# A change to a kernel

A Trainium2 kernel in Tile. Each change is traced through the code before it is run; then its result is given, and at the end why.

## The inputs

From the reference program:

~~~python
D_MODEL = 2048
BATCH = 1
SEQ = 256
DEPTH = 1
HEAD_DIM = 128
N_HEADS_A = 6
N_HEADS_B = 6
N_HEADS_C = 4
W_A = N_HEADS_A * HEAD_DIM
W_B = N_HEADS_B * HEAD_DIM
W_C = N_HEADS_C * HEAD_DIM
Q_RANK_A = 512
KV_RANK_A = 256
N_IDX_HEADS = 16
IDX_DIM = 64
TOPK_A_MAX = 256
MOBA_BLOCK = 256
MOBA_TOPK = 3
N_MEM = 256
N_ALIBI = N_HEADS_A + N_HEADS_B
N_GROUPS = 4
EXPERTS_PER_GROUP = 8
N_EXPERTS = N_GROUPS * EXPERTS_PER_GROUP
TOPK_IN_GROUP = 2
D_EXPERT = 512
Q_BLOCK = 128
ALPHA = (2 * DEPTH) ** 0.25
BETA = (8 * DEPTH) ** -0.25
NORM_EPS = 1e-5
NEG = -1e30
kernel_name = 'hybrid_dsa_moba_mem_hmoe_deepnorm'
~~~

The reference program's inputs, by name, type and shape:

~~~text
x: float32 [1, 256, 2048]
mem: float32 [1, 256, 2048]
w_mem_kv: float32 [2048, 1024]
w_in: float32 [1, 2048, 3664]
g_cq: float32 [1, 512]
g_ckv: float32 [1, 256]
g_kidx: float32 [1, 64]
b_kidx: float32 [1, 64]
w_uq: float32 [1, 512, 768]
w_uqi: float32 [1, 512, 1024]
w_ukv: float32 [1, 256, 1536]
w_up_a: float32 [1, 768, 2048]
w_up_b: float32 [1, 768, 2048]
w_up_c: float32 [1, 512, 2048]
w_gate: float32 [1, 2048, 6144]
b_gate: float32 [1, 6144]
w_o: float32 [1, 2048, 2048]
ln1_g: float32 [1, 2048]
ln1_b: float32 [1, 2048]
w_grp: float32 [1, 2048, 4]
b_grp: float32 [1, 4]
w_rt: float32 [1, 2048, 32]
b_rt: float32 [1, 32]
w1: float32 [1, 32, 2048, 512]
w3: float32 [1, 32, 2048, 512]
w2: float32 [1, 32, 512, 2048]
ln2_g: float32 [1, 2048]
ln2_b: float32 [1, 2048]
~~~

## The kernel

This version passes the check below. Parts that the changes do not touch are left out, as marked.

~~~python
from contextlib import ExitStack
import concourse.bass as bass
import concourse.tile as tile
from concourse import mybir
from concourse.masks import make_identity
from concourse._compat import with_exitstack
F32 = mybir.dt.float32
F32R = mybir.dt.float32r
BF16 = mybir.dt.bfloat16
I32 = mybir.dt.int32
U32 = mybir.dt.uint32
AF = mybir.ActivationFunctionType
ALU = mybir.AluOpType
AX = mybir.AxisListType
PSUM = bass.MemoryType.PSUM
P = 128
D = 2048
T = 256
NKT = D // P
HD = 128
HA, HB, HC = 6, 6, 4
NIH, IDIM = 16, 64
NM = 256
TOPK = T // 4
NG, EPG = 4, 8
NE = NG * EPG
DE = 512
SLOT = 32
NQ = NE // 4
ALPHA = 2.0 ** 0.25
EPS = 1e-5
BIG = 1e30
ISC = HD ** -0.5
SLOPES = [2.0 ** (-8.0 * i / (HA + HB)) for i in range(1, HA + HB + 1)]
W2D = 2 * D
NSK = 3
HALVES = 9, 11, 15
NW, NL = 36, 40
PRE = 2 * (NSK + 1)
WOL = (3, 9, 14, 20, 25, 31, 37, 43, 48, 53)
XL = (1, 5, 12, 18, 22)
KW = (6, 6, 6, 10, 4, 12)
SP, LATE = 3, 3
@with_exitstack
def hybrid_trunk(ctx: ExitStack, tc: tile.TileContext, xp, xT, memT, w_mem_kv, w_in, gq, gkv, g_kidx, b_kidx,
# ... lines 46 to 48 left out
    cst = ctx.enter_context(tc.tile_pool(name="cst", bufs=1))
    keep = ctx.enter_context(tc.tile_pool(name="keep", bufs=1))
    ident = cst.tile([P, P], F32, name="ident")
    make_identity(nc, ident)
    io = cst.tile([P, SLOT + 1], F32, name="io")
    nc.gpsimd.iota(io, pattern=[[1, SLOT + 1]], base=0, channel_multiplier=0, allow_small_or_imprecise_dtypes=True)
    io32, io1 = io[:, :SLOT], io[:, 1:]
    tri = cst.tile([P, P], BF16, name="tri")
    ones = cst.tile([P, P], BF16, name="ones")
    nc.vector.memset(ones, 1.0)
    nhalf = cst.tile([P, 1], F32, name="nhalf")
    nc.vector.memset(nhalf, -0.5)
    wb = ctx.enter_context(tc.tile_pool(name="wb", bufs=1))
    stt = wb.tile([P, 6 * 512], F32, name="stt")
    ph1 = ExitStack()
    cs1 = ph1.enter_context(tc.tile_pool(name="cs1", bufs=1, side="right"))
    gq_s = cs1.tile([P, 4], F32, name="gq_s")
    gkv_s = cs1.tile([P, 2], F32, name="gkv_s")
    bgd = ctx.enter_context(tc.tile_pool(name="drm", bufs=1, space=bass.MemoryType.DRAM)).tile([48, P], F32, name="bgd")
    g1p = cst.tile([P, NKT], F32, name="g1p")
    b1p = cst.tile([P, NKT], F32, name="b1p")
    g1n = cst.tile([P, NKT], F32, name="g1n")
    b1n = cst.tile([P, NKT], F32, name="b1n")
    wgr = cs1.tile([P, NKT, NW], F32, name="wgr")
    gw_s, bw_s = (cst.tile([P, NW], F32, name=n) for n in ("gw_s", "bw_s"))
    red = cs1.tile([P, 2, NW], F32, name="red")
    onf = cs1.tile([P, 1], F32, name="onf")
    def load_consts():
# ... lines 77 to 81 left out
        def turn():
            tp = pa.tile([P, 512], F32, name="bgt", tag="pa")
            nc.tensor.transpose(tp[:48, :P], bg_s, ident)
            nc.scalar.copy(bg_t, tp[:48, :P])
            nc.sync.dma_start(bgd, bg_t)
        later.append((20, turn))
# ... lines 88 to 92 left out
    def rsqrt_eps(pool, dst, src, scale, tag):
        t = pool.tile([P, 1], F32, name=f"re_{tag}", tag="re")
        nc.vector.tensor_scalar(t, src, scale, EPS, ALU.mult, ALU.add)
        nc.gpsimd.tensor_tensor(dst, t, nhalf, ALU.pow)
    wsp = ph1.enter_context(tc.tile_pool(name="wsp", bufs=3, side="right"))
    xms = [ExitStack(), ExitStack()]
    xmb, xma = (x.enter_context(tc.tile_pool(name=n, bufs=2, side="right")) for x, n in zip(xms[::-1], ("xmb", "xma")))
    k2 = ctx.enter_context(tc.tile_pool(name="k2", bufs=1))
    slots = [k2.tile([P, W2D], F32, name=f"wk{i}") for i in range(NSK)]
    mos = ExitStack()
    g8 = mos.enter_context(tc.tile_pool(name="g8", bufs=6))
    mo = mos.enter_context(tc.tile_pool(name="mo", bufs=4))
    wks = ExitStack()
    wk = wks.enter_context(tc.tile_pool(name="wk", bufs=2))
    ps1 = ExitStack()
    pj = ps1.enter_context(tc.tile_pool(name="pj", bufs=4, space=PSUM))
    pa = ps1.enter_context(tc.tile_pool(name="pa", bufs=3, space=PSUM))
    class Ring:
        def __init__(self, t, o, n, w):
            self.v, self.i = [t[:, o + k * w:o + (k + 1) * w] for k in range(n)], -1
        def __call__(self):
            self.i += 1
            return self.v[self.i % len(self.v)]
# ... lines 116 to 122 left out
        def __init__(self, H, L, per):
            self.Ht, self.Lt, self.per = H, L, per
        def H(self, kt, a=0, b=T):
            return self.Ht[kt // self.per][:, kt % self.per, a:b]
        def L(self, kt, a=0, b=T):
            return self.Lt[kt // self.per][:, kt % self.per, a:b]
    def split(h, l, src):
        nc.scalar.copy(h, src)
        nc.vector.tensor_tensor(l, src, h.bitcast(F32), ALU.subtract)
    def act_tiles(pool, nm):
        ts = [q.tile([P, 8, T], F32R, name=f"{nm}{n}", tag="a") for q, n in zip(pool, ("H0", "L0", "H1", "L1"))]
        return Act(ts[0::2], ts[1::2], 8)
    stg = Ring(stt, 0, 6, 512)
    def load_part(a, src, kt, n, nm, st=None):
        if st is None:
            st = stg()[:, :n * T].rearrange("p (k t) -> p k t", t=T)
        nc.sync.dma_start(st, src[:, kt:kt + n, :])
        o = kt % 8
        split(a.Ht[kt // 8][:, o:o + n, :], a.Lt[kt // 8][:, o:o + n, :], st)
    units = []
    R = {}
    def proj(src, c0, n, act, nkt, kind, evac, last=False, k0=0):
        state = {}
        kp = 2 if n == 256 else 1
        nu = nkt // kp
        for u in range(nu):
            def ld(u=u):
                st = state["s", u] = stg()
                R["ld"] = nc.sync.dma_start(st[:, :kp * n].rearrange("p (k n) -> p k n", k=kp),
                                  src[(k0 + u * kp) * P:(k0 + (u + 1) * kp) * P, c0:c0 + n].rearrange("(k p) n -> p k n", p=P))
            def sp(u=u):
                wh, wl = (wsp.tile([P, 512], F32R, name=t, tag=t) for t in ("wh", "wl"))
                split(wh[:, :kp * n], wl[:, :kp * n], state.pop(("s", u))[:, :kp * n])
                state[u] = (wh, wl)
            def mm(u=u, cs=(0, 1)):
                if u == 0:
                    state["ps"] = [pj.tile([P, 512], F32, name=f"ps{h}", tag="ps") for h in range(2 if kind == "S" or n > 256 else 1)]
                ps = state["ps"]
                a = act()
                for k in range(kp):
                    wh, wl = (t[:, k * n:(k + 1) * n] for t in state[u])
                    kt = k0 + u * kp + k
                    st_, sp_ = kt == k0, kt == k0 + nkt - 1
                    if kind == "W":
                        for b in range(n // P):
                            o = ps[b // 2][:, b % 2 * T:b % 2 * T + T]
                            hb, lb = wh[:, b * P:(b + 1) * P], wl[:, b * P:(b + 1) * P]
                            nc.tensor.matmul(o, hb, a.H(kt), start=st_ and b % 2 == 0, stop=False,
                                             skip_group_check=True)
                            nc.tensor.matmul(o, hb, a.L(kt), start=False, stop=False, skip_group_check=True)
                            nc.tensor.matmul(o, lb, a.H(kt), start=False, stop=sp_, skip_group_check=True)
                    else:
# ... lines 175 to 180 left out
            def run(u=u):
                mm(u, (0,) if last and u >= nu - 3 else (0, 1))
                if u < nu - 1:
                    return
                if not last:
                    return evac(state["ps"])
                evac(state["ps"], (0,))
                mm(u - 2, (1,))
                mm(u - 1, (1,))
                logit_step(len(WO) - 1, 0)
                mm(u, (1,))
                R["fin"] = state["ps"][1]
            units.append((ld, sp, run))
    def proj_cols(src, c0, ncols, act, nkt, kind, evac):
        for o in range(0, ncols, 512):
            n = min(512, ncols - o)
            proj(src, c0 + o, n, act, nkt, kind, lambda ps, o=o, n=n: evac(ps, o, n))
    A = {}
    A["x"] = act_tiles((xma, xma, xmb, xmb), "x")
    xst = [mo.tile([P, 8, T], F32, name=f"xst{i}", tag="a") for i in range(2)]
    X = lambda: A["x"]
    cqL = g8.tile([P, 8, T], F32R, name="cqL", tag="g")
    ckL = g8.tile([P, 8, T], F32R, name="ckL", tag="g")
# ... lines 204 to 206 left out
    wi = wk.tile([P, 2, NIH], F32, name="wi", bufs=1)
    bgb = wk.tile([P, 512], F32, name="bgb", bufs=1)
    bg_s = wk.tile([P, 48], F32, name="bg_s", bufs=1)
    bg_t = wk.tile([48, P], F32, name="bg_t", bufs=1)
    later = []
    def latent(ps, c, n, a, gs, nm):
        sq = t512()
        ss = wk.tile([P, 1], F32, name=f"ss_{nm}", tag="ss")
        nc.scalar.activation(sq[:, :n], ps, AF.Square, accum_out=ss)
        rs = wk.tile([P, 1], F32, name=f"rs_{nm}", tag="rs")
# ... lines 217 to 219 left out
        def rest():
            tp = pa.tile([P, 4, P], F32, name=f"tp_{nm}", tag="pa")
            kn = n // P
            for k in range(kn):
                nc.tensor.transpose(tp[:, k, :], cn[:, k * P:(k + 1) * P], ident)
            cg = t512().rearrange("p (k t) -> p k t", t=P)
            nc.vector.tensor_tensor(cg[:, :kn], tp[:, :kn], gs.unsqueeze(2).to_broadcast([P, kn, P]), ALU.mult)
            split(a.Ht[0][:, 0:kn, c * P:(c + 1) * P], a.Lt[0][:, 0:kn, c * P:(c + 1) * P], cg[:, :kn])
        later.append((10, rest))
    def ev_cq(ps):
        for c in range(2):
            latent(ps[c], c, 512, A["cq"], gq_s, f"cq{c}")
    def ev_ckv(ps):
        for c in range(2):
            st = wk.tile([P, 6], F32, name=f"kst{c}", tag="kst")
            mv = wk.tile([P, 2], F32, name=f"kmv{c}", tag="kmv")
            nc.vector.bn_stats(st, ps[c][:, 256:320])
            nc.vector.bn_aggr(mv, st)
            rs = wk.tile([P, 1], F32, name=f"krs{c}", tag="rs")
# ... lines 239 to 245 left out
            def rest(c=c, kc=kc):
                tp = pa.tile([P, 512], F32, name=f"ktp{c}", tag="pa")
                nc.tensor.transpose(tp[:, :P], kc.rearrange("p a b -> p (a b)"), ident)
                nc.scalar.copy(kiT[:, c * P:(c + 1) * P], tp[:, :P])
            later.append((10, rest))
            latent(ps[c][:, :256], c, 256, A["ckv"], gkv_s, f"kv{c}")
    proj(w_in, 0, 512, X, NKT, "S", ev_cq)
    proj(w_in, 512, 336, X, NKT, "S", ev_ckv)
    mkv = g8.tile([P, 8, T], F32, name="mkv", tag="g")
    mk = mkv[:, 0:4]
    mv_ = mkv[:, 4:8].rearrange("p (c a) b -> p c (a b)", c=2)
    def blk_evac(dst, scale=None):
        def ev(ps, o, n):
            for b in range(0, n // P, 2):
                d = dst(o // P + b)
                s = ps[b // 2].rearrange("p (k t) -> p k t", k=2)
                if (b // 2) % 2 == 0:
                    nc.scalar.mul(d, s, 1.0 if scale is None else scale)
                else:
                    nc.vector.tensor_scalar(d, s, 1.0 if scale is None else scale, None, ALU.mult)
        return ev
    def tok_evac(dst):
        def ev(ps, o, n):
            nc.scalar.copy(dst[:, 0, o:o + n], ps[0][:, :n])
            nc.vector.tensor_copy(dst[:, 1, o:o + n], ps[1][:, :n])
        return ev
    qct = g8.tile([P, 8, T], F32, name="qct", tag="g")
    proj_cols(w_in, 3152, 512, X, NKT, "W", blk_evac(lambda b: qct[:, b:b + 2], ISC))
    M = lambda: A["m"]
    proj(w_mem_kv, 0, 512, M, NKT, "W", lambda ps: blk_evac(lambda b: mk[:, b:b + 2])(ps, 0, 512))
    proj(w_mem_kv, 512, 512, M, NKT, "S", lambda ps: tok_evac(mv_)(ps, 0, 512))
    slots.append(keep.tile([P, W2D], F32, name="wkk"))
    qa, ka = (slots[3][:, h * D:(h + 1) * D].rearrange("p (k t) -> p k t", t=T) for h in range(2))
    va = va_[:, 0:6].rearrange("p (c a) b -> p c (a b)", c=2)
    CQ, CKV = (lambda: A["cq"]), (lambda: A["ckv"])
# ... lines 281 to 285 left out
    qb = g8.tile([P, 8, T], F32, name="qb", tag="g")
    kb = g8.tile([P, 8, T], F32, name="kb", tag="g")
# ... lines 288 to 294 left out
    def mk_vb():
        t = g8.tile([P, 8, T], F32, name="vb", tag="g")
        vbt["v"] = t[:, 0:6].rearrange("p (c a) b -> p c (a b)", c=2)
# ... lines 298 to 302 left out
    def by_chunk(t):
        return t.rearrange("p (c a) b -> p c (a b)", c=2)
    def gate_evac(ps, o, late):
        t = by_chunk(gt[o // 1024])
        for c in range(2):
            d = t[:, c, o % 1024:o % 1024 + 512]
            nc.vector.tensor_tensor(d, ps[c], bgb, ALU.add)
            if late:
                nc.scalar.activation(d, d, AF.Sigmoid)
    def load_bias(o):
        nc.sync.dma_start(bgb, bgd[o // P:o // P + 4, :].rearrange("a b -> (a b)").partition_broadcast(P))
    def gate_sigmoid(k, b):
        t = gt[k][:, 2 * b:2 * b + 2].rearrange("p k t -> p (k t)")
        nc.scalar.activation(t, t, AF.Sigmoid)
    GO = [0, 2, 4, 1, 3, 5]
# ... lines 318 to 321 left out
    O = {}
    mg = {}
    class OAct:
        def __init__(self, b0):
            self.b0 = b0
        def H(self, kt, a=0, b=T):
            return O["a"].H(self.b0 + kt, a, b)
        def L(self, kt, a=0, b=T):
            return O["a"].L(self.b0 + kt, a, b)
    def up_evac(br, s):
        def gslice(b):
            return by_chunk(gt[b * 2 + s // 2])[:, :, (s % 2) * 512:(s % 2) * 512 + 512]
        def turned(c):
            g0, m, o = gslice(0), mg["a"], (s % 2) * 4
            tp = pa.tile([P, 4, P], F32, name=f"mt{s}{c}", tag="pa")
            for k in range(4):
                nc.tensor.transpose(tp[:, k, :], g0[:, c, k * P:(k + 1) * P], ident)
            cs = slice(c * P, (c + 1) * P)
            split(m.Ht[s // 2][:, o:o + 4, cs], m.Lt[s // 2][:, o:o + 4, cs], tp)
        def ev(ps):
            g = gslice(br)
            for c in range(2):
                nc.vector.tensor_tensor(g[:, c], ps[c], g[:, c], ALU.mult)
            if br:
                g0 = gslice(0)
                nc.vector.tensor_tensor(g0, g0, g, ALU.add)
                if br == 2:
                    for c in range(2):
                        later.append((2 + c, lambda c=c: turned(c)))
# ... lines 351 to 355 left out
    WO = [(0, 512, 0), (512, 512, 4), (1024, 512, 8), (1536, 256, 12), (1792, 256, 14)]
    def load_x(i):
        o, w, kt = WO[i]
        for c in range(2):
            nc.sync.dma_start(x1p[c][:, kt:kt + w // P], xp[c * P:(c + 1) * P, kt:kt + w // P, :])
# ... lines 361 to 380 left out
    V = tc.keep_in_program_order
    def residual_sum(i, c, ps, half):
        _, w, kt = WO[i]
        nj = w // P
        a = x1p[c][:, kt:kt + nj]
        return nc.vector.scalar_tensor_tensor(a, a, 1.0 if half else ALPHA,
                                              ps[:, :w].rearrange("t (p j) -> t j p", j=nj), ALU.mult, ALU.add)
    def row_stats(c, k):
        return nc.vector.bn_stats(R["st"][:, c, k // 2, :], x1p[c][:, k:k + 2].rearrange("t j p -> t (j p)"))
    def last_steps(c, ps):
        V(residual_sum(len(WO) - 1, c, ps, 1))
        yield
        V(row_stats(c, NKT - 2))
        yield
        V(nc.vector.bn_aggr(mv1[:, c], R["st"][:, c]))
        yield
        V(nc.vector.tensor_scalar(re1[:, c:c + 1], mv1[:, c, 1:2], 1.0, EPS, ALU.mult, ALU.add))
        V(nc.gpsimd.tensor_tensor(rs1[:, c:c + 1], re1[:, c:c + 1], nhalf, ALU.pow))
        yield
        V(nc.vector.tensor_scalar(nm1[:, c:c + 1], mv1[:, c, 0:1], -1.0, None, ALU.mult))
        yield
    def logit_step(i, c, between=None):
        o, w, kt = WO[i]
        nj = w // P
        if i == 0 and c == 0:
            R["lg"] = pa.tile([P, 2, 256], F32, name="lg", tag="lg", bufs=1)
        lg = R["lg"]
        tp = pa.tile([P, 4, P], F32, name=f"xt{c}{i}", tag="pa")
        for j in range(nj):
            nc.tensor.transpose(tp[:, j, :], x1p[c][:, kt + j, :], ident)
        xt = R["xs"] if nj == 4 else R["xs"][:, 2 * c:2 * c + 2]
        V(nc.scalar.copy(xt[:, :nj], tp[:, :nj]))
        if between:
            between()
        for j in range(nj):
            nc.tensor.matmul(lg[:, c, :NW], xt[:, j, :], wgr[:, kt + j, :],
                             start=(kt + j == 0 and c == 0), stop=(kt + j == NKT - 1), skip_group_check=True)
    for half in range(2):
        for i, (o, w, _) in enumerate(WO):
            proj(w_o, o, w, lambda: mg["a"], NKT // 2, "S", wo_evac(i, half), half == 1 and i == len(WO) - 1, 8 * half)
    n7 = len(units)
    def idx_steps(c):
        if True:
            ws = P * (c + 1)
            sc = scs[c]
            for hp in range(0, 8, 2):
                pts = [pa.tile([P, 2, T], F32, name=f"ip{c}{hp}{j}", tag="pa") for j in range(2)]
# ... lines 428 to 439 left out
            m8 = wk.tile([P, 8], F32, name=f"m8{c}", tag="m8")
# ... lines 441 to 449 left out
    def head(nm, q, k, v, ob, bias, slope):
        pT = pTr().rearrange("p (k t) -> p k t", t=T)
        for c in range(2):
            ws = T if bias is None else P * (c + 1)
            sp = pa.tile([P, 512], F32, name=f"sp{nm}{c}", tag="pa")
# ... lines 455 to 460 left out
            nm_ = wk.tile([P, 1], F32, name=f"mx{nm}{c}", tag="mx")
            nc.vector.tensor_reduce(nm_, s[:, :ws], AX.X, ALU.max, negate=True)
            p = sr() if bias is None else s
            sm = wk.tile([P, 1], F32, name=f"sm{nm}{c}", tag="sm")
            nc.scalar.activation(p[:, :ws], s[:, :ws], AF.Exp, bias=nm_, accum_out=sm)
            rc = wk.tile([P, 1], F32, name=f"rc{nm}{c}", tag="rc")
# ... lines 467 to 469 left out
            tp = pa.tile([P, 2, P], F32, name=f"pp{nm}{c}", tag="pa")
            n = ws // P
            for j in range(n):
                nc.tensor.transpose(tp[:, j, :], p[:, j * P:(j + 1) * P], ident)
            nc.scalar.copy(pT[:, :n, c * P:(c + 1) * P], tp[:, :n])
            yield
        op = pa.tile([P, 512], F32, name=f"op{nm}", tag="pa")
# ... lines 477 to 483 left out
    def hsl(h):
        return slice(h * HD, (h + 1) * HD)
    def attn_A(h):
        return head(f"a{h}", qa[:, h, :], ka[:, h, :], lambda sc, h=h: va[:, sc, hsl(h)], h,
                            lambda c: R[f"da{c}"], SLOPES[2 * h])
    def attn_C(h):
        return head(f"c{h}", qct[:, h, :], mk[:, h, :], lambda sc, h=h: mv_[:, sc, hsl(h)], HA + HB + h,
                            None, None)
    def attn_B(h):
        return head(f"b{h}", qb[:, h, :], kb[:, h, :], lambda sc, h=h: vbt["v"][:, sc, hsl(h)], HA + h,
                            lambda c: dist[c], SLOPES[2 * h + 1])
# ... lines 495 to 497 left out
    def step():
        k = 0
        while k < min(2, len(fill)):
            try:
                next(fill[k])
                k += 1
            except StopIteration:
                fill.pop(k)
    def emit(lo, hi, filler=False):
        for i in range(lo, hi):
            for k, lead in ((0, 5), (1, 2)):
                while emitted[k] < min(len(units), i + 1 + lead):
                    u = emitted[k]
                    if k == 0 and u in hooks:
                        hooks[u]()
                    units[u][k]()
# ... lines 514 to 517 left out
            for n, f in todo:
                if n > 1:
                    later.append((n - 1, f))
                else:
                    f()
            if filler and i % SP == 0:
                step()
    def keep_warm(n, t=None):
        if t is None:
            t = pa.tile([P, P], F32, name="warm", tag="pa")
        for _ in range(n):
            nc.tensor.matmul(t, ones, ones, start=True, stop=True)
        return t
    def load_m(q):
        if q == 0:
            A["m"] = act_tiles((mo,) * 4, "m")
        load_part(A["m"], memT, 2 * q, 2, "m")
    def routers():
# ... lines 536 to 548 left out
        def sums():
            ps = pa.tile([P, 2, NW], F32, name="psr", tag="pa")
            nc.tensor.matmul(ps, onf.to_broadcast([P, P]), red, start=True, stop=True)
            nc.vector.tensor_copy(gw_s, ps[:, 0, :])
            nc.vector.tensor_tensor(bw_s, ps[:, 1, :], bw_s, ALU.add)
        later.append((6, sums))
    LAST = [(0, 1024), (1024, 512), (1536, 512)]
    class Stream:
        def __init__(self, first):
            self.i, self.slot, self.free, self.done, self.once, self.ln = 0, {}, [], set(), set(), None
            u = []
            for q in range(NQ):
                u += [(k, q, c, e) for c in range(2) for k in "13" for e in range(4)]
                if first and q == NQ - 1:
                    u += [("n", q, k, (n, h)) for n, (_, w) in enumerate(LAST) for k in range(2) for h in range(w // 512)]
                else:
                    u += [("2", q, k, e) for k in range(2) for e in range(4)]
            if first:
                a, b, c = HALVES
                self.jobs = [(k, h) for k in u[:a] for h in ((0, 2), (2, 4))] + [(k, (0, 4)) for k in u[a:b - 1]]
# ... lines 569 to 572 left out
        def add(self, ts, once=False):
            self.free += [(t, None) for t in ts]
            if once:
                self.once |= {id(t) for t in ts}
        def ready(self):
            k, h = self.jobs[self.i]
            if k in self.slot:
                old = self.slot[k][1]
            else:
                if self.ln is not None and k[1] == NQ - 1 and (k[0] == "n" or k[2] == 1):
                    self.free = [f for f in self.free if f[0] is not self.ln]
                if not self.free:
                    return False
                old = self.free[0][1]
            return old is None or (old, h[1] - 1) in self.done
        def load(self):
            if R.get("ld") is None:
                return self.load_now()
            with tc.issue_after(R["ld"].ins):
                self.load_now()
        def load_now(self):
            assert self.ready()
            k, part = self.jobs[self.i]
            self.i += 1
            if k not in self.slot:
                self.slot[k] = self.free.pop(0)
            t = self.slot[k][0]
            kind, q, c, e = k
            if kind == "n":
# ... lines 602 to 618 left out
        def need(self, key):
            while key not in self.slot or any(j[0] == key for j in self.jobs[self.i:self.i + 12]):
                self.load()
            return self.slot[key][0]
        def used(self, keys, n=4):
            for k in keys:
                t = self.slot[k][0]
                if (k, 0) not in self.done and id(t) not in self.once:
                    self.free.append((t, k))
                self.done |= {(k, i) for i in range(n)}
            while self.i < len(self.jobs) and self.ready():
                self.load()
    main = Stream(True)
    main.add(slots)
    for i in range(8):
        hooks[2 * i] = lambda i=i: load_part(A["x"], xT, 2 * i, 2, "x",
# ... lines 635 to 650 left out
    for n, i in enumerate(GO):
        gt[i] = g8.tile([P, 8, T], F32, name=f"g{i}", tag="g")
        for k in range(gu):
            emit(n4 + n * gu + k, n4 + n * gu + k + 1, True)
            if n == LATE and k % 2 and k // 2 < 4 * LATE:
                gate_sigmoid(GO[k // 8], k // 2 % 4)
            if n >= LATE and k % 8 == 4 and main.i < PRE:
                main.load()
            if n == 4 and k == 4:
                routers()
        if n == LATE - 1:
# ... lines 662 to 668 left out
    g16 = ctx.enter_context(tc.tile_pool(name="g16", bufs=1, reuse_waits="tile"))
    slots += [g16.tile([P, W2D], F32, name=f"wg{i}") for i in range(4)]
    wx = g16.tile([P, W2D], F32, name="wx")
    x1n = [[stt[:, o:o + 1024].rearrange("t (k p) -> t k p", p=P) for o in v] for v in ((0, 1024), (2048,))]
    x1p = [wx[:, c * D:(c + 1) * D].rearrange("t (k p) -> t k p", p=P) for c in range(2)]
    w2k = ctx.enter_context(tc.tile_pool(name="w2k", bufs=2, reuse_waits="tile"))
    cs2 = ctx.enter_context(tc.tile_pool(name="cs2", bufs=1, reuse_waits="tile"))
    mv1 = cs2.tile([P, 2, 2], F32, name="mv1")
    rs1, nm1, re1, nb1 = (cs2.tile([P, 2], F32, name=n) for n in ("rs1", "nm1", "re1", "nb1"))
    lgt = cs2.tile([P, 2, NL], F32, name="lgt")
    nc.vector.memset(lgt, -3e38)
    R["xs"] = w2k.tile([P, 4, P], F32, name="xs", bufs=1)
    R["st"] = w2k.tile([P, 2, 8, 6], F32, name="st1", bufs=1)
    main.ln = slots[-1]
    main.add(slots[NSK + 1:])
    for i in range(n6, n7):
        emit(i, i + 1)
        k = i - n6
        if k == (n7 - n6) // 2 - 1:
            xms[0].close()
            ap = ctx.enter_context(tc.tile_pool(name="ap", bufs=1, reuse_waits="tile"))
            acc2 = ap.tile([P, W2D], F32, name="acc")
            main.add([acc2], True)
        if k in XL:
            with tc.issue_after(R["ld"].ins):
                load_x(XL.index(k))
        if k in WOL:
            main.load()
    xms[1].close()
    yp_ = ctx.enter_context(tc.tile_pool(name="yb", bufs=1, reuse_waits="tile"))
    yb2 = yp_.tile([P, W2D], F32, name="yb")
    main.add([yb2], True)
    gl, el = lgt[:, :, NE:], lgt[:, :, :NE]
    gv, ev = (cs2.tile([P, 2, 8], F32, name=n) for n in ("gv", "ev"))
    gi = ei = cs2.tile([P, 2, 8], U32, name="ei")
    gne = cs2.tile([P, 2, NG], F32, name="gne")
    def normalise(c, *ss):
        for s in ss:
            v = x1p[c][:, 4 * s:4 * s + 4]
            d = x1n[c][s // 2][:, :, 64 * (s % 2):64 * (s % 2) + 64]
            if s < 3:
                vd = [(v.rearrange("t j (p a) -> t a j p", a=2), d.rearrange("t (a j) p -> t a j p", a=2))]
            else:
                vd = [(v[:, 2 * h:2 * h + 2].rearrange("t j (p b) -> t b j p", b=4),
                       d[:, :, 32 * h:32 * h + 32].rearrange("t (b j) p -> t b j p", b=4)) for h in range(2)]
            for v, d in vd:
                V(nc.scalar.activation(d, v, AF.Identity, scale=rs1[:, c:c + 1], bias=nb1[:, c:c + 1]))
# ... lines 716 to 752 left out
    pp = pa.tile([P, 2, NE], F32, name="pos", tag="pa")
    R["ld"] = None
    main.load()
    steps = {"a": route_steps(0), "b": last_steps(1, R["fin"]), "c": route_steps(1)}
    for k in "aaabab":
        next(steps[k])
    warm = keep_warm(KW[0])
    logit_step(len(WO) - 1, 1, lambda: keep_warm(KW[1], warm))
    normalise(0, 2, 3)
    main.add([wx])
    main.load()
    keep_warm(KW[2], warm)
    for k in "ababab":
        next(steps[k])
    ph1.close()
    rt = ctx.enter_context(tc.tile_pool(name="rt", bufs=1, reuse_waits="tile"))
    xgp = ctx.enter_context(tc.tile_pool(name="xgp", bufs=1, reuse_waits="tile"))
    x1n[1].append(xgp.tile([P, 8, P], F32, name="x1n"))
    xg = xgp.tile([P, NKT, P], F32, name="xg")
    xsf = R["xs"].rearrange("p a b -> p (a b)")
    rows = xsf[:32, 256:512]
    R["ld"] = None
    acc = [acc2[:, c * D:(c + 1) * D] for c in range(2)]
    yb, hb, tmp = (yb2[:, a:b] for a, b in ((0, D), (D, D + DE), (D + 2 * DE, D + 3 * DE)))
    hT = yb2[:, D + DE:D + 2 * DE].rearrange("p (k t) -> p k t", k=4)
    nc.sync.dma_start(rows, ln_rows)
    PS = {}
    def psum2():
        ps1.close()
        for n, b in (("py", 4), ("phh", 1), ("pm", 1)):
            PS[n] = ctx.enter_context(tc.tile_pool(name=n, bufs=b, space=PSUM, reuse_waits="tile"))
    o2 = rt.tile([P, 2, 2, NE], BF16, name="o2")
    o12 = rt.tile([P, 2, NE], BF16, name="o12")
    posm1 = rt.tile([P, 2, NE], F32, name="posm1")
    S0 = rt.tile([P, 2, 4, SLOT], F32, name="S0")
    for k in "aaaa":
        next(steps[k])
    keep_warm(KW[3], warm)
    for k in "caca":
        next(steps[k])
    main.load()
    comb = rt.tile([P, 2, NE], F32, name="comb")
    ez = rt.tile([P, 2, NL], F32, name="ez")
    gs = rt.tile([P, 2], F32, name="gs")
    es = rt.tile([P, 2], F32, name="es")
    def weights():
        for sl, m in ((slice(NE, NL), gv), (slice(0, NE), ev)):
            n = sl.stop - sl.start
            nc.vector.tensor_tensor(ez[:, :, sl], lgt[:, :, sl], m[:, :, 0:1].to_broadcast([P, 2, n]), ALU.subtract)
        V(nc.scalar.activation(ez, ez, AF.Exp))
        nc.vector.tensor_reduce(gs, ez[:, :, NE:], AX.X, ALU.add)
        nc.vector.tensor_tensor(ez[:, :, :NE], ez[:, :, :NE], o12, ALU.mult)
        nc.vector.tensor_reduce(es, ez[:, :, :NE], AX.X, ALU.add)
        nc.vector.tensor_tensor(es, es, gs, ALU.mult)
        nc.vector.reciprocal(es, es)
        nc.vector.tensor_tensor(comb, ez[:, :, :NE], es.unsqueeze(2).to_broadcast([P, 2, NE]), ALU.mult)
        pc = pa.tile([P, 512], F32, name="cnt", tag="lg", bufs=1)
        nc.tensor.matmul(pc[:, :NE], ones, o12[:, 0], start=True, stop=False)
        nc.tensor.matmul(pc[:, :NE], ones, o12[:, 1], start=False, stop=True)
        nc.vector.tensor_reduce(mxc, pc[:, :NE], AX.X, ALU.max)
        nc.vector.tensor_scalar(thr[:, :7], io1[:, :7], float(SLOT), mxc, ALU.mult, ALU.is_lt)
        nc.vector.tensor_reduce(nrf, thr[:, :7], AX.X, ALU.add)
        nc.vector.tensor_copy(nri, nrf)
    mxc = rt.tile([P, 1], F32, name="mxc")
    thr = rt.tile([P, 8], F32, name="thr")
    nrf = rt.tile([P, 1], F32, name="nrf")
    nri = rt.tile([P, 1], I32, name="nri")
    st2 = rt.tile([P, 2, 4, 6], F32, name="st2")
    def row_bcast(ps, r):
        for k in range(2):
            nc.tensor.matmul(ps[:, k * 256:(k + 1) * 256], ident[0:32, r + k:r + k + 1].to_broadcast([32, P]), rows,
                             start=True, stop=True)
    def residual(s):
        gb, bb = (PS["py"].tile([P, 512], F32, name=f"{n}{s}", tag="yp") for n in ("gb", "bb"))
        row_bcast(gb, 2 * s)
        row_bcast(bb, 8 + 2 * s)
        for c in range(2):
            a = acc[c][:, s * 512:(s + 1) * 512]
            nc.vector.tensor_tensor(tmp.rearrange("t (p j) -> t j p", j=8),
                                    x1n[c][s // 2][:, :, 64 * (s % 2):64 * (s % 2) + 64],
                                    gb.rearrange("t (p j) -> t j p", j=8), ALU.mult)
            nc.vector.tensor_tensor(tmp, tmp, bb, ALU.add)
            nc.vector.scalar_tensor_tensor(a, tmp, ALPHA, a, ALU.mult, ALU.add)
    def stats2(c, o, w):
        for k in range(o // 512, (o + w) // 512):
            nc.vector.bn_stats(st2[:, c, k, :], acc[c][:, k * 512:(k + 1) * 512])
    def moe_round(ws, first):
        def select(q):
            nc.vector.tensor_tensor(S0, posm1[:, :, 4 * q:4 * q + 4].unsqueeze(3).to_broadcast([P, 2, 4, SLOT]),
                                    io1.unsqueeze(1).unsqueeze(1).to_broadcast([P, 2, 4, SLOT]), ALU.is_equal)
            return S0
        def gather(S, k4, gp, c, pin=lambda i: i):
            for j in range(4):
                pin(nc.tensor.matmul(gp[:, j, :], x1n[c][k4 // 2][:, 4 * (k4 % 2) + j, :], S[:, c].rearrange("p e s -> p (e s)"),
                                     start=(c == 0 and j == 0), stop=(c == 1), skip_group_check=True))
        def gathered(xg, k4, gp, pin=lambda i: i):
            for j in range(4):
                kt = k4 * 4 + j
                if j % 2:
                    pin(nc.scalar.activation(xg[:, kt], gp[:, j], AF.Identity, scale=g1n[:, kt:kt + 1],
                                             bias=b1n[:, kt:kt + 1]))
                else:
                    nc.vector.tensor_scalar(xg[:, kt], gp[:, j], g1n[:, kt:kt + 1], b1n[:, kt:kt + 1],
                                            ALU.mult, ALU.add)
        def scatter(q, S):
            Sc = S
            ScT = xsf[:, :256].rearrange("p (c t) -> p c t", c=2)
            tp = (pa.tile([P, 2, P], F32, name="sct0", tag="pa") if first and q == 0 else
                  PS["pm"].tile([P, 2, P], F32, name=f"sct{q}", tag="lt"))
            nc.vector.tensor_tensor(Sc, S, comb[:, :, 4 * q:4 * q + 4].unsqueeze(3).to_broadcast([P, 2, 4, SLOT]),
                                    ALU.mult)
            for c in range(2):
                nc.tensor.transpose(tp[:, c, :], Sc[:, c].rearrange("p e s -> p (e s)"), ident)
            nc.scalar.copy(ScT, tp)
            return ScT
        def prepare(q):
            S = select(q)
            for k4 in range(4):
                gp = PS["pm"].tile([P, 4, P], F32, name=f"gp{q}{k4}", tag="lt" if k4 % 2 else "lg")
                for c in range(2):
                    gather(S, k4, gp, c)
                gathered(xg, k4, gp)
            return S
        def hidden(q, c, k, xg, h, j0=0, j1=8):
            keys = [(k, q, c, e) for e in range(4)]
            wt = [ws.need(x).rearrange("p (j n) -> p j n", j=8) for x in keys]
            for j in range(j0, j1):
                for e in range(4):
                    nc.tensor.matmul(h[32 * e:32 * e + 32, :], xg[:, 8 * c + j, 32 * e:32 * e + 32],
                                     wt[e][:, j, :], start=(c == 0 and j == 0), stop=(c == 1 and j == 7),
                                     skip_group_check=True)
            ws.used(keys, j1 // 2)
        def combine(q, o, w, yp, ScT, then=None, cps=None):
            sln = slice(o, o + w)
            y = yb[:, sln]
            if (o // 512) % 2 and then is None:
                nc.vector.tensor_copy(y, yp[:, :w])
            else:
                nc.scalar.copy(y, yp[:, :w])
            for c in range(2):
                if cps:
                    nc.tensor.matmul(cps[c], ScT[:, c, :], y, start=False, stop=True)
                    then(c)
                    continue
                cp = PS["pm"].tile([P, 512], F32, name=f"cp{q}{o}{c}", tag="lg" if c else "lt")
                nc.tensor.matmul(cp[:, :w], ScT[:, c, :], y, start=True, stop=True)
                if first and q == 0:
                    nc.vector.tensor_copy(acc[c][:, sln], cp[:, :w])
                else:
                    nc.vector.tensor_tensor(acc[c][:, sln], acc[c][:, sln], cp[:, :w], ALU.add)
        if first:
            S = S0
            g0 = [pj.tile([P, 4, P], F32, name=f"g0{k}", tag="ps") for k in range(4)]
            for k4 in range(2):
                gather(S, k4, g0[k4], 0)
            keep_warm(KW[4], warm)
            for _ in steps["c"]:
                pass
            keep_warm(KW[5], warm)
        else:
            nx = prepare(0)
        for q in range(NQ):
            if first and q == 0:
                h1, h3 = (pa.tile([P, DE], F32, name=f"h{k}0", tag="pa") for k in (1, 3))
                for k4 in range(2):
                    gather(S, k4, g0[k4], 1)
                    gathered(xg, k4, g0[k4], V)
                hidden(0, 0, "1", xg, h1, 0, 2)
                hidden(0, 0, "1", xg, h1, 2, 4)
                for k4 in range(2, 4):
                    gather(S, k4, g0[k4], 0, V)
                    gather(S, k4, g0[k4], 1)
                    gathered(xg, k4, g0[k4], V)
                    if k4 == 2:
                        hidden(0, 0, "1", xg, h1, 4)
                weights()
                hidden(0, 0, "3", xg, h3)
                hidden(0, 1, "1", xg, h1)
                hidden(0, 1, "3", xg, h3)
            else:
                S = nx
                h1 = PS["phh"].tile([P, DE], F32, name=f"h1{q}", tag="h1")
                h3 = PS["phh"].tile([P, DE], F32, name=f"h3{q}", tag="h3")
                for c in range(2):
                    hidden(q, c, "1", xg, h1)
                    hidden(q, c, "3", xg, h3)
                    if first and c == 0 and q <= 4:
                        residual(q - 1)
                    if first and c == 0 and q == NQ - 1:
                        load_ln2()
            ScT = scatter(q, S)
            nc.scalar.activation(hb, h1, AF.Silu)
            nc.vector.tensor_tensor(hb, hb, h3, ALU.mult)
            if first and q == 0:
                psum2()
            tp = PS["pm"].tile([P, 4, P], F32, name=f"ht{q}", tag="lt")
            for k in range(4):
                nc.tensor.transpose(tp[:, k, :], hb[:, k // 2 * 256 + k % 2:(k // 2 + 1) * 256:2], ident)
            nc.vector.tensor_copy(hT, tp)
            if q + 1 < NQ and not (first and q == 0):
                nx = prepare(q + 1)
            def yp_tile(n):
                return PS["py"].tile([P, 512], F32, name=f"yp{q}{n}", tag="yp")
            if first and q == NQ - 1:
                return last_slices(q, hT, ScT, yp_tile, combine)
            yps = [yp_tile(n) for n in range(4)]
            for k in range(2):
                keys = [("2", q, k, e) for e in range(4)]
                wt = [ws.need(x).rearrange("p (j n) -> p j n", j=2) for x in keys]
                for j in range(2):
                    for n in range(4):
                        for e in range(4):
                            nc.tensor.matmul(yps[n][32 * e:32 * e + 32, :], hT[:, 2 * k + j, 32 * e:32 * e + 32],
                                             wt[e][:, j, n * 512:(n + 1) * 512], start=(k + j == 0), stop=(k + j == 2),
                                             skip_group_check=True)
                ws.used(keys)
                if first and q == 0 and k == 0:
                    nx = prepare(1)
            for n in range(4):
                combine(q, n * 512, 512, yps[n], ScT)
    def last_slices(q, hT, ScT, yp_tile, combine):
        wt = {k: t.rearrange("p (e j n) -> p e j n", j=2, n=LAST[k[3][0]][1])
              for k, (t, _) in main.slot.items() if k[0] == "n"}
        assert main.i == len(main.jobs) and len(wt) == 2 * sum(w // 512 for _, w in LAST)
        def go(after, combine=combine):
            for n, (o, w) in enumerate(LAST):
                yps = [yp_tile(f"{n}{i}") for i in range(w // 512)]
                ne = W2D // (2 * w)
                for k in range(2):
                    for j in range(2):
                        for i, yp in enumerate(yps):
                            for e in range(4):
                                nc.tensor.matmul(yp[32 * e:32 * e + 32, :], hT[:, 2 * k + j, 32 * e:32 * e + 32],
                                                 wt["n", q, k, (n, e // ne)][:, e % ne, j, i * 512:(i + 1) * 512],
                                                 start=(k + j == 0), stop=(k + j == 2), skip_group_check=True)
                for i, yp in enumerate(yps):
                    after(o // 512 + i, lambda o=o + 512 * i, yp=yp, **kw: combine(q, o, 512, yp, ScT, **kw))
        return go
    def load_ln2():
        for i, t in enumerate(ln2):
            for s in range(4):
                ps = PS["py"].tile([P, 512], F32, name=f"l2p{i}{s}", tag="yp")
                row_bcast(ps, 16 + 8 * i + 2 * s)
                nc.scalar.copy(t[:, s * 512:(s + 1) * 512], ps)
    def second_norm():
        for c in range(2):
            nc.vector.bn_aggr(mv2[:, c], st2[:, c])
            nc.vector.tensor_scalar(re2[:, c:c + 1], mv2[:, c, 1:2], 1.0, EPS, ALU.mult, ALU.add)
            nc.gpsimd.tensor_tensor(rs2[:, c:c + 1], re2[:, c:c + 1], nhalf, ALU.pow)
            nc.vector.scalar_tensor_tensor(nb2[:, c:c + 1], mv2[:, c, 0:1], -1.0, rs2[:, c:c + 1], ALU.mult, ALU.mult)
        g2, b2 = ln2
        plan = [("B", 0), ("C", 2), ("B", 4), ("E", 6), ("B", 1), ("E", 3), ("B", 5), ("B", 7)]
        for path, i in plan:
            c, sl = i % 2, slice((i // 2) * 512, (i // 2 + 1) * 512)
            a = acc[c][:, sl]
            if path == "B":
                nc.vector.scalar_tensor_tensor(a, a, mv2[:, c, 0:1], g2[:, sl], ALU.subtract, ALU.mult)
                nc.vector.scalar_tensor_tensor(a, a, rs2[:, c:c + 1], b2[:, sl], ALU.mult, ALU.add)
            else:
                nc.scalar.activation(a, a, AF.Identity, scale=rs2[:, c:c + 1], bias=nb2[:, c:c + 1])
                (nc.gpsimd if path == "C" else nc.vector).tensor_tensor(a, a, g2[:, sl], ALU.mult)
                nc.gpsimd.tensor_tensor(a, a, b2[:, sl], ALU.add)
            nc.sync.dma_start(out[c * P:(c + 1) * P, sl], a)
    mv2 = rt.tile([P, 2, 2], F32, name="mv2")
    nm2, re2, rs2, nb2 = (rt.tile([P, 2], F32, name=n) for n in ("nm2", "re2", "rs2", "nb2"))
    dg = yb2[:, D:D + DE].rearrange("p (k t) -> p k t", t=P)
    V2 = tc.keep_in_program_order
    def fast_tail(go):
        g2, b2 = ln2
        ws = {}
        def piece(c, i):
            return acc[c][:, i * 512:(i + 1) * 512]
        def prefill(c, i, t):
            ws[c, i] = t
            V2(nc.tensor.matmul(t, ident, b2[:, i * 512:(i + 1) * 512], start=True, stop=False))
        def chain(c):
            V2(nc.vector.bn_stats(st2[:, c, 3, :], sums[c]))
            V2(nc.vector.bn_aggr(mv2[:, c], st2[:, c]))
            V2(nc.vector.tensor_scalar(re2[:, c:c + 1], mv2[:, c, 1:2], 1.0, EPS, ALU.mult, ALU.add))
            V2(nc.gpsimd.tensor_tensor(rs2[:, c:c + 1], re2[:, c:c + 1], nhalf, ALU.pow))
            V2(nc.vector.tensor_scalar(nm2[:, c:c + 1], mv2[:, c, 0:1], -1.0, None, ALU.mult))
        def after(i, comb_):
            if i < 3:
                comb_()
                for c in range(2):
                    stats2(c, i * 512, 512)
                    if (c, i) != (1, 2):
                        nc.vector.tensor_tensor(piece(c, i), piece(c, i), g2[:, i * 512:(i + 1) * 512], ALU.mult)
                if i == 2:
                    for c in range(2):
                        V2(nc.tensor.matmul(sums[c], ident, piece(c, 3), start=True, stop=False))
                    for c in range(2):
                        prefill(c, 0, PS["pm"].tile([P, 512], F32, name=f"w{c}0", tag="lg" if c else "lt"))
                return
            comb_(then=chain, cps=sums)
        sums = [PS["phh"].tile([P, 512], F32, name=f"sum{c}", tag=f"h{1 + 2 * c}") for c in range(2)]
        go(after)
        for c, i in ((0, 1), (0, 2), (1, 1)):
            prefill(c, i, PS["py"].tile([P, 512], F32, name=f"w{c}{i}", tag="yp"))
        for c in range(2):
            V2(nc.scalar.activation(nb2[:, c:c + 1], rs2[:, c:c + 1], AF.Identity, scale=nm2[:, c:c + 1]))
            V2(nc.scalar.activation(dg[:, c], ident, AF.Identity, scale=nb2[:, c:c + 1]))
            if c == 0:
                V2(nc.scalar.activation(dg[:, 2], ident, AF.Identity, scale=rs2[:, 0:1]))
        for c, i in ((0, 0), (0, 2), (1, 0), (1, 1), (0, 1)):
            whole = (c, i) == (0, 1)
            V2(nc.tensor.matmul(ws[c, i], dg[:, c], g2[:, i * 512:(i + 1) * 512], start=False, stop=not whole))
            if whole:
                V2(nc.tensor.matmul(ws[c, i], dg[:, 2], piece(c, i), start=False, stop=True))
        def store(c, i):
            nc.sync.dma_start(out[c * P:(c + 1) * P, i * 512:(i + 1) * 512], piece(c, i))
        def first_op(c, i):
            a = piece(c, i)
            V2(nc.vector.scalar_tensor_tensor(a, sums[c] if i == 3 else a, mv2[:, c, 0:1], g2[:, i * 512:(i + 1) * 512],
                                              ALU.subtract, ALU.mult))
        def last_op(c, i):
            a = piece(c, i)
            V2(nc.vector.scalar_tensor_tensor(a, a, rs2[:, c:c + 1], ws.get((c, i), b2[:, i * 512:(i + 1) * 512]),
                                              ALU.mult, ALU.add))
            store(c, i)
        first_op(0, 3)
        first_op(1, 3)
        last_op(0, 3)
        first_op(1, 2)
        for c, i in ((0, 0), (1, 3), (0, 2), (1, 2), (1, 0), (1, 1)):
            last_op(c, i)
        V2(nc.scalar.copy(piece(0, 1), ws[0, 1]))
        store(0, 1)
    ln2 = [main.ln[:, :D], main.ln[:, D:]]
    go = moe_round(main, True)
    nr = nc.values_load(nri[0:1, 0:1], min_val=0, max_val=7)
    with tc.If(nr > 0) as cmp:
        go(lambda i, comb_: comb_())
        with tc.For_i(0, nr, 1):
            nc.vector.tensor_scalar(posm1, posm1, -float(SLOT), None, ALU.add)
            more = Stream(False)
            more.add([t for t in slots if t is not main.ln] + [wx])
            moe_round(more, False)
        for c in range(2):
            stats2(c, 0, D)
        second_norm()
    with cmp.Else():
        fast_tail(go)
def layout(inp):
    import numpy as np
    a = {k: np.asarray(v) for k, v in inp.items()}
    def act(v):
        return np.ascontiguousarray(v[0].T.reshape(NKT, P, T).transpose(1, 0, 2))
    def cols(v):
        return np.ascontiguousarray(v.reshape(-1, P).T)
    def perm(v):
        v = v.reshape(D, -1)
        lo = v[:1536].reshape(3, P, 4, -1).transpose(1, 0, 2, 3).reshape(P, 12, -1)
        hi = v[1536:].reshape(2, P, 2, -1).transpose(1, 0, 2, 3).reshape(P, 4, -1)
        return np.ascontiguousarray(np.concatenate([lo, hi], axis=1))
    wgr = perm(np.concatenate([a["w_rt"][0], a["w_grp"][0]], axis=1))
    bgr = np.concatenate([a["b_rt"][0], a["b_grp"][0]])
    return [
        ("xp", perm(a["x"][0].T).transpose(2, 1, 0)), ("xT", act(a["x"])), ("memT", act(a["mem"])), ("w_mem_kv", a["w_mem_kv"]),
        ("w_in", a["w_in"][0]), ("gq", cols(a["g_cq"][0])), ("gkv", cols(a["g_ckv"][0])),
        ("g_kidx", a["g_kidx"][0]), ("b_kidx", a["b_kidx"][0]), ("w_uq", a["w_uq"][0]), ("w_uqi", a["w_uqi"][0]),
        ("w_ukv", a["w_ukv"][0]), ("w_up_a", a["w_up_a"][0]), ("w_up_b", a["w_up_b"][0]),
        ("w_up_c", a["w_up_c"][0]), ("w_gate", a["w_gate"][0]), ("bg", cols(a["b_gate"][0])), ("w_o", a["w_o"][0]),
        ("w_gr", wgr),
        ("b_gr", bgr),
        ("ln1_gp", perm(a["ln1_g"][0])[:, :, 0]), ("ln1_bp", perm(a["ln1_b"][0])[:, :, 0]), ("w1", a["w1"][0]), ("w3", a["w3"][0]),
        ("w2", a["w2"][0]),
        ("ln_rows", np.concatenate([a[k][0].reshape(8, 256) for k in ("ln1_g", "ln1_b", "ln2_g", "ln2_b")])),
    ]
_OUTS = [((T, D), 'float32')]
def kernel(**inputs):
# ... lines 1124 to 1130 left out
    for name, a in layout(inputs):
        a = _np.ascontiguousarray(a)
        arrays[f"in_{name}_dram"] = a
        args.append(nc.dram_tensor(f"in_{name}_dram", a.shape, _mybir.dt.from_np(a.dtype), kind="ExternalInput").ap())
    for i, (shape, dtype) in enumerate(_OUTS):
        dt = _mybir.dt.from_np(_np.dtype(dtype))
        args.append(nc.dram_tensor(f"out_{i}_dram", shape, dt, kind="ExternalOutput").ap())
# ... lines 1138 to 1142 left out
~~~

## The check

Each version is built for the chip and then run in the instruction-level simulator with its race detector on. The run must end, and the outputs must be finite and agree with the reference within bounds. A version can fail by a data race, a semaphore race, a deadlock, NaN or inf, wrong values, a read of memory that it has not written, or a refusal by the build. The simulator fills memory that was never written with NaN and refuses most reads of bytes that still belong to an earlier tile. Tile gives a tile its slot at its first write; tiles of one tag take their slots in the order in which the code first writes them, while other ready work may be reordered; a deadlock over slots is found when the kernel is built.

## Change 1, to the kernel above

~~~diff
--- before.py
+++ after.py
@@ -781,6 +781,7 @@
         ps1.close()
         for n, b in (("py", 4), ("phh", 1), ("pm", 1)):
             PS[n] = ctx.enter_context(tc.tile_pool(name=n, bufs=b, space=PSUM, reuse_waits="tile"))
+        PS["h"] = [PS["phh"].tile([P, 512], F32, name=f"hh{k}") for k in range(2)]
     o2 = rt.tile([P, 2, 2, NE], BF16, name="o2")
     o12 = rt.tile([P, 2, NE], BF16, name="o12")
     posm1 = rt.tile([P, 2, NE], F32, name="posm1")
@@ -900,6 +901,17 @@
                     nc.vector.tensor_copy(acc[c][:, sln], cp[:, :w])
                 else:
                     nc.vector.tensor_tensor(acc[c][:, sln], acc[c][:, sln], cp[:, :w], ALU.add)
+        def activated(q, S, h1, h3):
+            ScT = scatter(q, S)
+            nc.scalar.activation(hb, h1, AF.Silu)
+            nc.vector.tensor_tensor(hb, hb, h3, ALU.mult)
+            if first and q == 0:
+                psum2()
+            tp = PS["pm"].tile([P, 4, P], F32, name=f"ht{q}", tag="lt")
+            for k in range(4):
+                nc.tensor.transpose(tp[:, k, :], hb[:, k // 2 * 256 + k % 2:(k // 2 + 1) * 256:2], ident)
+            nc.vector.tensor_copy(hT, tp)
+            return ScT
         if first:
             S = S0
             g0 = [pj.tile([P, 4, P], F32, name=f"g0{k}", tag="ps") for k in range(4)]
@@ -931,8 +943,7 @@
                 hidden(0, 1, "3", xg, h3)
             else:
                 S = nx
-                h1 = PS["phh"].tile([P, DE], F32, name=f"h1{q}", tag="h1")
-                h3 = PS["phh"].tile([P, DE], F32, name=f"h3{q}", tag="h3")
+                h1, h3 = PS["h"]
                 for c in range(2):
                     hidden(q, c, "1", xg, h1)
                     hidden(q, c, "3", xg, h3)
@@ -940,21 +951,18 @@
                         residual(q - 1)
                     if first and c == 0 and q == NQ - 1:
                         load_ln2()
-            ScT = scatter(q, S)
-            nc.scalar.activation(hb, h1, AF.Silu)
-            nc.vector.tensor_tensor(hb, hb, h3, ALU.mult)
-            if first and q == 0:
-                psum2()
-            tp = PS["pm"].tile([P, 4, P], F32, name=f"ht{q}", tag="lt")
-            for k in range(4):
-                nc.tensor.transpose(tp[:, k, :], hb[:, k // 2 * 256 + k % 2:(k // 2 + 1) * 256:2], ident)
-            nc.vector.tensor_copy(hT, tp)
+                        def rest():
+                            hidden(q, 1, "1", xg, h1)
+                            hidden(q, 1, "3", xg, h3)
+                            return last_slices(q, hT, activated(q, S, h1, h3), combine)
+                        return rest
+            if first and q == 2:
+                R["nr"] = nc.values_load(nri[0:1, 0:1], min_val=0, max_val=7)
+            ScT = activated(q, S, h1, h3)
             if q + 1 < NQ and not (first and q == 0):
                 nx = prepare(q + 1)
             def yp_tile(n):
                 return PS["py"].tile([P, 512], F32, name=f"yp{q}{n}", tag="yp")
-            if first and q == NQ - 1:
-                return last_slices(q, hT, ScT, yp_tile, combine)
             yps = [yp_tile(n) for n in range(4)]
             for k in range(2):
                 keys = [("2", q, k, e) for e in range(4)]
@@ -970,13 +978,13 @@
                     nx = prepare(1)
             for n in range(4):
                 combine(q, n * 512, 512, yps[n], ScT)
-    def last_slices(q, hT, ScT, yp_tile, combine):
+    def last_slices(q, hT, ScT, combine):
         wt = {k: t.rearrange("p (e j n) -> p e j n", j=2, n=LAST[k[3][0]][1])
               for k, (t, _) in main.slot.items() if k[0] == "n"}
         assert main.i == len(main.jobs) and len(wt) == 2 * sum(w // 512 for _, w in LAST)
         def go(after, combine=combine):
             for n, (o, w) in enumerate(LAST):
-                yps = [yp_tile(f"{n}{i}") for i in range(w // 512)]
+                yps = [PS["py"].tile([P, 512], F32, name=f"yp{q}{n}{i}", tag="yp") for i in range(w // 512)]
                 ne = W2D // (2 * w)
                 for k in range(2):
                     for j in range(2):
@@ -1045,7 +1053,7 @@
                         prefill(c, 0, PS["pm"].tile([P, 512], F32, name=f"w{c}0", tag="lg" if c else "lt"))
                 return
             comb_(then=chain, cps=sums)
-        sums = [PS["phh"].tile([P, 512], F32, name=f"sum{c}", tag=f"h{1 + 2 * c}") for c in range(2)]
+        sums = PS["h"]
         go(after)
         for c, i in ((0, 1), (0, 2), (1, 1)):
             prefill(c, i, PS["py"].tile([P, 512], F32, name=f"w{c}{i}", tag="yp"))
@@ -1079,10 +1087,11 @@
         V2(nc.scalar.copy(piece(0, 1), ws[0, 1]))
         store(0, 1)
     ln2 = [main.ln[:, :D], main.ln[:, D:]]
-    go = moe_round(main, True)
-    nr = nc.values_load(nri[0:1, 0:1], min_val=0, max_val=7)
+    rest = moe_round(main, True)
+    state = main.i, dict(main.slot), list(main.free), set(main.done)
+    nr = R["nr"]
     with tc.If(nr > 0) as cmp:
-        go(lambda i, comb_: comb_())
+        rest()(lambda i, comb_: comb_())
         with tc.For_i(0, nr, 1):
             nc.vector.tensor_scalar(posm1, posm1, -float(SLOT), None, ALU.add)
             more = Stream(False)
@@ -1092,7 +1101,8 @@
             stats2(c, 0, D)
         second_norm()
     with cmp.Else():
-        fast_tail(go)
+        main.i, main.slot, main.free, main.done = state
+        fast_tail(rest())
 def layout(inp):
     import numpy as np
     a = {k: np.asarray(v) for k, v in inp.items()}
~~~

### Trace

1. Hunks, in order.
- `psum2`: adds `PS["h"]`, two [128,512] fp32 PSUM tiles `hh0`, `hh1` in pool `phh` (bufs=1).
- `activated`: the old block (scatter, Silu, multiply by `h3`, `psum2`, transposes into `hT`) becomes a function returning `ScT`.
- `moe_round`: `h1, h3 = PS["h"]` replaces per-trip tiles of tags `h1`, `h3`.
- At `first`, q=7, c=0 the round returns a closure `rest`. At `first`, q=2 `R["nr"]` is loaded. The old `last_slices` return goes.
- `last_slices`: loses `yp_tile` and allocates `yp` tiles itself.
- `fast_tail`: `sums = PS["h"]`.
- End: stream state is saved, `rest()` runs in each branch, and Else restores the state first.

2. PSUM space. Old: `py` 4 banks, `phh` tags h1 and h3, `pm` tags lt and lg: 4+2+2 = 8. New: `phh` holds hh0 and hh1, 2048 bytes each, one bank each. Could both share one slot, since bufs=1 and no tag is written? `slots = [k2.tile([P, W2D], F32, name=f"wk{i}") ...]` in a bufs=1 pool keeps three tiles live at once, named the same way and used independently, so distinct names give distinct slots. The total stays 8, and `sums` no longer asks for tags h1 and h3.

3. Existence of `PS["h"]` before use. Trip q=0 (first) takes `h1, h3` from `pa`, then `activated` calls Silu and the multiply, then `psum2()`, which closes `ps1` and makes the tiles. Trip q=1 reads `PS["h"]`. In the repeat round (`first` False) q=0 already takes the else branch, long after `psum2`. No first read precedes creation.

4. Reuse of one tile over trips. q=1: `hidden(1,0,"1")` writes hh0 with `start=(c == 0 and j == 0)` in each of four 32-partition quadrants (`h[32 * e:32 * e + 32, :]`), c=1, j=7 stops, then `nc.scalar.activation(hb, h1, AF.Silu)` reads hh0 and VectorE reads hh1. q=2 starts again on the same banks. Can the PE overwrite before ScalarE has read? The accesses name one tile, so read-then-write is a tracked dependency and the matmul waits. The Trainium skill's PSUM page says a first matmul clears the written bits over its bank and the quadrants written; no other group lives in those banks, and the four `e` quadrants are cleared separately, so stale sums of q=1 are overwritten.

5. The early return. Trip q=7, c=0: `hidden(7,0,"1")`, `hidden(7,0,"3")`, then `load_ln2()`, then `return rest`. The condition needs `first`, so the repeat round runs its whole loop. hh0 and hh1 are left half accumulated. `rest` continues with c=1, where `start` is False for every j and `stop` comes at j=7. Does anything touch those banks between? `load_ln2` writes `PS["py"]` tiles and `main.ln`; neither is hh. The open sum therefore survives to either branch, and only one branch runs.

6. Stream bookkeeping, by count. `slots` holds 3+1+4 = 8 tiles; `wx` makes 9; without `main.ln`, 8 are usable at the end. q=7 has 8 c=0 jobs, 8 c=1 jobs, then n jobs: LAST[0] gives 2·2, the other two 2 each, in total 8. After `hidden(7,0,"3")` marks its keys used, the c=1 jobs can take the eight usable tiles. The n jobs must wait for c=1 keys, so they are loaded by `used` inside `rest`: four after "1" and four after "3". `assert main.i == len(main.jobs) and len(wt) == 2 * sum(...)` wants 8: 2·(2+1+1) = 8. Python evaluates the argument `activated(...)` and both `hidden` calls before the body of `last_slices`, so the assertion sees the finished stream.

7. Does Else also load the n slices? The If branch mutates `main.free`, `main.slot` and `main.done` in place. `state = main.i, dict(main.slot), list(main.free), set(main.done)` copies each beforehand, the slot values being tuples. `main.i, main.slot, main.free, main.done = state` precedes `fast_tail(rest())`. The second `rest()` thus begins from the same index and emits the eight loads again. Without the restore Else would read tiles nobody loaded on its path. `once` is not changed by `used`, and `jobs` is fixed. The body of `load_now` for kind "n" is partly left out; nothing is claimed of it beyond the printed lines.

8. `main.ln` against the later loads. `load_ln2` writes `ln2` before the branch while n loads are emitted after it. Could an n load land on it? `ready` drops `self.ln` when `k[1] == NQ - 1 and (k[0] == "n" or k[2] == 1)`, and does so on every call needing a new slot. The LN2 rows stay intact.

9. Values crossing into the branches. `xg` comes from `prepare(7)` in trip q=6 and nothing rewrites it before `rest`. `S` is `S0`; `scatter` multiplies it in place once per executed branch. `comb`, `xsf[:, :256]`, `hb` and `hT` are outer tiles; `rows` is `xsf[:32, 256:512]`, which ScT does not cover. Closure names q=7, S, h1 and h3 are stable because the function returned.

10. `R["nr"]` at q=2. `nri` is written by `weights()` in trip q=0 through `nc.vector.tensor_copy(nri, nrf)`; the read two trips later is a tracked read-after-write. Nothing rewrites `nri` afterwards: the repeat round never calls `weights`. `nr` is then used in `tc.If` and `tc.For_i`, as a value held on the engines. No line between reassigns it, and trip 2 always executes, so the key exists.

11. `fast_tail`. `sums[c]` first gets `V2(nc.tensor.matmul(sums[c], ident, piece(c, 3), start=True, stop=False))` at i=2. Before it `rest()` has emitted Silu and the multiply reading hh0 and hh1; same-tile tracking makes the PE wait for both. Its `then` path adds with `start=False, stop=True`, then `bn_stats` reads. Both shapes are [128,512] since DE=512, and fp32. In If, the repeat round starts hh0 anew after the first Silu; the loop back edge is a full barrier.

12. Slot order of `pm` and `py` inside a branch: sct7 (lt) is copied out to ScT, ht7 (lt) is copied out to `hT`, then `cp` tiles alternate lt and lg, each read by the accumulate add. In Else `w{c}0` take lt and lg after the last `cp`. The last slice uses `cps=sums` and asks for no pm slot, so the long-lived w tiles block nothing. `yp` tiles: 2+1+1 = 4 banks, the three prefills reuse freed ones. Is a tile's name repeated in both branches a trouble? `sct1` is made both in the first round and in the repeat round, so repeated names already build.

13. DMAs in flight at the branch. The c=1 weight loads may still be running on entry; the consuming matmuls in either branch carry the wait. The DMA page says only the full completion count means that data landed; the waits are generated from tile history, and no hand-written semaphore was removed. The n loads overwrite c=1 tiles after their matmuls, a tracked write-after-read.

14. Weighing. No fault was found on the printed lines. The riskiest new access is the n weight tiles read in Else after the If branch has already advanced the stream, and the line that closes it is `main.i, main.slot, main.free, main.done = state`. Next is the half-accumulated hh0 and hh1 crossing the branch, closed by `start=(c == 0 and j == 0)`. The remaining risk lies in the left-out `load_now` and in how loads inside both branches are built. The forecast is a pass.

Verdict before the run: it passes the check (chance of passing: 83 in 100).

### Result

The version passed the check.

## Why change 1 passed

A near version deadlocked:

~~~text
DeadlockException: Deadlock detected!
Tile h10_10483 (needed by I-10417, BassTileLoopBlock from kernel.py::1095) is waiting for a slot of tag 'h1' of pool 'phh' (bufs=1); all of that tag's slots are held by h17_10118.
If the tiles on a line above must be live at the same time, raise bufs= for their tag or give some of them another tag.
  line 1148, in kernel: with _tile.TileContext(nc) as tc:
~~~

From that version to this one:

~~~diff
--- before.py
+++ after.py
@@ -782,4 +782,5 @@
         for n, b in (("py", 4), ("phh", 1), ("pm", 1)):
             PS[n] = ctx.enter_context(tc.tile_pool(name=n, bufs=b, space=PSUM, reuse_waits="tile"))
+        PS["h"] = [PS["phh"].tile([P, 512], F32, name=f"hh{k}") for k in range(2)]
     o2 = rt.tile([P, 2, 2, NE], BF16, name="o2")
     o12 = rt.tile([P, 2, NE], BF16, name="o12")
@@ -943,6 +944,5 @@
             else:
                 S = nx
-                h1 = PS["phh"].tile([P, DE], F32, name=f"h1{q}", tag="h1")
-                h3 = PS["phh"].tile([P, DE], F32, name=f"h3{q}", tag="h3")
+                h1, h3 = PS["h"]
                 for c in range(2):
                     hidden(q, c, "1", xg, h1)
@@ -1054,5 +1054,5 @@
                 return
             comb_(then=chain, cps=sums)
-        sums = [PS["phh"].tile([P, 512], F32, name=f"sum{c}", tag=f"h{1 + 2 * c}") for c in range(2)]
+        sums = PS["h"]
         go(after)
         for c, i in ((0, 1), (0, 2), (1, 1)):
~~~

The easiest place to break is the slot of the hidden sums across the branch. In the near version q=7 makes `h1{q}` with `tag="h1"` in `phh` (bufs=1). Its c=0 half is written before `tc.If`, and `rest()` adds the c=1 half and reads it in both branches. The repeat round, inside `tc.For_i`, then asks for a new tile of tag `h1` at q=0.

The message names exactly this pair: `h10_10483`, needed by the BassTileLoopBlock, waits while `h17_10118` holds the tag's only slot. Why it is still held is not in the message. The likely reason is Tile's rule that a tile's release depends on all its accessors: `h17` is written before `tc.If` and used inside it, so it keeps its slot until the `If` ends, and the loop inside waits for a release that stands behind it.

The passing line is `PS["h"] = [PS["phh"].tile([P, 512], F32, name=f"hh{k}") ...]` with `h1, h3 = PS["h"]`. No trip asks `phh` for a slot again; reuse becomes an ordinary dependency within one tile, and `start=(c == 0 and j == 0)` opens each new sum. `sums = PS["h"]` keeps `phh` at two banks. Before the change, Silu and the multiply by `h3` at q=7 stood ahead of `tc.If`, so `h17` had no use in either branch.

On a chip. No chip run of this version is shown, and a pass in the simulator leaves that open.

The trace in hindsight. The forecast was right. The bank sum 4+2+2 = 8, the eight usable weight tiles, the eight n jobs and the four `yp` banks all recount.

Steps 2, 4, 5 and 11 decided it: distinct slots, a sum left open across the branch, and reuse ordered as one tile. The gap is in step 12, which weighed slot order only "inside a branch"; no step said that a tagged tile used in both branches could hold its slot past the loop, the very danger the shared tiles remove.

Steps 6 and 7 rested partly on the left-out `load_now`. The pass settles, for the checker, that the n loads emitted in both branches build, and how they run only in the branch that was taken.

To carry over. When the last uses of a tile from a bufs=1 tag move into both branches of an `If`, check whether a loop in either branch asks for that tag again, since a tile written before the `If` and used inside it keeps its slot until the `If` ends.
